# A change to a kernel

A Trainium2 kernel in Tile. Each change is traced through the code before it is run; then its result is given, and at the end why.

## The inputs

From the reference program:

~~~python
D_MODEL = 2048
BATCH = 1
SEQ = 256
DEPTH = 2
CHUNK = 64
N_A_LAYERS = DEPTH // 2
N_B_LAYERS = DEPTH - N_A_LAYERS
RWKV_HEAD = 64
RWKV_HEADS = D_MODEL // RWKV_HEAD
DECAY_LORA = 96
AAA_LORA = 96
MV_LORA = 64
GATE_LORA = 256
N_MIX = 6
LNX_EPS = 1e-5 * RWKV_HEAD
FOX_HEAD = 128
FOX_HEADS = D_MODEL // FOX_HEAD
Q_BLOCK = 128
D_FF = 4 * D_MODEL
RMS_EPS = 1e-6
kernel_name = "rwkv7_fox_yoco_hybrid"
_drawn_inputs = setup_inputs
def setup_inputs(seed: int = 0) -> dict:
    key = jax.random.key(seed)
    ks = iter(jax.random.split(key, 40))
    D = D_MODEL
    nrm = lambda shape, scale: jax.random.normal(next(ks), shape, jnp.float32) * scale
    unif = lambda shape, lo, hi: jax.random.uniform(next(ks), shape, jnp.float32, lo, hi)
    na, nb = N_A_LAYERS, N_B_LAYERS
    return {
        "x": nrm((BATCH, SEQ, D), 1.0),
        "mix_norm": 1.0 + nrm((DEPTH, D), 0.02),
        "ffn_norm": 1.0 + nrm((DEPTH, D), 0.02),
        "final_norm": 1.0 + nrm((D,), 0.02),
        "rwkv_x_mix": unif((na, N_MIX, D), 0.0, 1.0),
        "rwkv_w_rkv": nrm((na, 3, D, D), D ** -0.5),
        "rwkv_w0": unif((na, D), -6.0, -1.0),
        "rwkv_w1": nrm((na, D, DECAY_LORA), D ** -0.5),
        "rwkv_w2": nrm((na, DECAY_LORA, D), 0.5 * DECAY_LORA ** -0.5),
        "rwkv_a0": nrm((na, D), 0.1),
        "rwkv_a1": nrm((na, D, AAA_LORA), D ** -0.5),
        "rwkv_a2": nrm((na, AAA_LORA, D), AAA_LORA ** -0.5),
        "rwkv_v0": nrm((na - 1, D), 0.1),
        "rwkv_v1": nrm((na - 1, D, MV_LORA), D ** -0.5),
        "rwkv_v2": nrm((na - 1, MV_LORA, D), MV_LORA ** -0.5),
        "rwkv_g1": nrm((na, D, GATE_LORA), D ** -0.5),
        "rwkv_g2": nrm((na, GATE_LORA, D), GATE_LORA ** -0.5),
        "rwkv_k_k": 0.85 + nrm((na, D), 0.02),
        "rwkv_k_a": 1.0 + nrm((na, D), 0.02),
        "rwkv_r_k": nrm((na, RWKV_HEADS, RWKV_HEAD), 0.1),
        "rwkv_lnx_w": 1.0 + nrm((na, D), 0.02),
        "rwkv_lnx_b": nrm((na, D), 0.02),
        "rwkv_w_o": nrm((na, D, D), D ** -0.5),
        "kv_norm": 1.0 + nrm((D,), 0.02),
        "w_kvf": nrm((D, 2 * D + FOX_HEADS), D ** -0.5),
        "b_f": nrm((FOX_HEADS,), 0.1),
        "fox_w_q": nrm((nb, D, D), D ** -0.5),
        "fox_w_o": nrm((nb, D, D), D ** -0.5),
        "mlp_w_up": nrm((DEPTH, D, D_FF), D ** -0.5),
        "mlp_w_down": nrm((DEPTH, D_FF, D), D_FF ** -0.5),
    }
def setup_inputs(seed=0):
    import zlib
    import numpy as np
    out = dict(_drawn_inputs(seed))
    spreads = {}
    factors = {'final_norm': 25.468,
     'rwkv_w1': 4.344,
     'rwkv_w2': 4.286,
     'rwkv_k_k': 17.761,
     'rwkv_k_a': 4.313,
     'rwkv_lnx_w': 5.174,
     'rwkv_lnx_b': 4.873,
     'kv_norm': 16.942,
     'b_f': 2.721,
     'ffn_norm': 2.735}
    for name, (base, spread) in spreads.items():
        noise = np.random.default_rng([zlib.crc32(name.encode()), seed]).standard_normal(out[name].shape)
        drawn = base * np.exp(spread * noise) if base else spread * noise
        out[name] = __import__('jax').numpy.asarray(drawn.astype(out[name].dtype))
    for name, factor in factors.items():
        out[name] = (out[name] * factor).astype(out[name].dtype)
    return out
~~~

## The kernel

This version passes the check below. Parts that the changes do not touch are left out, as marked.

~~~python
import math
from contextlib import ExitStack
import numpy as np
import concourse.bass as bass
import concourse.tile as tile
from concourse import mybir
from concourse._compat import with_exitstack
F32 = mybir.dt.float32
F32R = mybir.dt.float32r
F16 = mybir.dt.float16
AF = mybir.ActivationFunctionType
ALU = mybir.AluOpType
PSUM = bass.MemoryType.PSUM
DRAM = bass.MemoryType.DRAM
P = 128
T = 256
D = 2048
KT = D // P
FF = 4 * D
CH = 64
NCH = T // CH
NPAIR = D // P
HEADS = 16
LN_EPS = 1e-5 * 64
RMS_EPS = 1e-6
CDEC = math.exp(-0.5)
NEG = -1.0e30
WK, WRAW, WSP = 4, 3, 3
# ... lines 29 to 35 stand in the diff
    for k, n in d.items():
        r[k] = (o, n)
        o += n
    return r, o
C32_OFF, C32_N = _offsets(C32)
C16_OFF, C16_N = _offsets(C16)
def shape_constants():
    p = np.arange(P)
    q = p % CH
# ... lines 45 to 51 stand in the diff
    c["scan"] = np.tile((np.arange(T) % CH != 0)[None, :], (P, 1))
    c["causal"] = np.where(p[None, :] <= p[:, None], 0.0, NEG)
    a32 = np.concatenate([np.asarray(c[k], np.float32) for k in C32], axis=1)
    e = {}
    for s in range(6):
        b = 1 << s
        m = half & (q[:, None] // (2 * b) == q[None, :] // (2 * b)) & (q[:, None] // b % 2 == 1) \
            & (q[None, :] // b % 2 == 0)
        f = np.eye(P) - m
        e[f"ib{s}"] = np.concatenate([f[0:CH, 0:CH], f[CH:P, CH:P]], axis=0)
        if s == 0:
            e["ib0t"] = np.concatenate([f[0:CH, 0:CH].T, f[CH:P, CH:P].T], axis=0)
    e["ids"] = np.concatenate([np.eye(CH), np.eye(CH)], axis=0)
    a16 = np.concatenate([np.asarray(e[k], np.float16) for k in C16], axis=1)
# ... lines 66 to 74 stand in the diff
}
SHARE_A = {"h": 3, "l": 3}
SHARE_B = {"h": 8, "l": 5}
PLAN_A = {
    "mr": (3.117, 3.255), "gk2": (2.804, 3.767), "prep5": (4.812, 5.199), "gk3": (3.779, 4.774), "gk0": (0.018, 1.0),
    "lw": (1.301, 1.351), "prep1": (2.24, 2.752), "prep7": (5.997, 6.874), "prep3": (3.133, 3.994),
    "prep6": (5.44, 5.729), "la": (-0.073, 0.944), "mv": (5.546, 6.186), "mk": (-0.011, 0.967),
    "prep0": (1.549, 2.333), "prep4": (3.923, 4.327), "prep2": (2.968, 3.282), "lg": (3.551, 4.149),
    "h": (-0.438, 0.641), "gate": (5.522, 6.28), "gk1": (2.069, 2.581), "inv0": (5.268, 6.426), "gr0": (3.9, 4.8),
    "gr1": (4.8, 5.5), "gr2": (5.5, 6.222), "gr3": (6.294, 6.9),
# ... lines 85 to 93 left out
AFTER = {"gate": ["lg"], "mv": [f"gk{g}" for g in range(4)], "mr": [],
         "wo2": ["rec5"], "wo3": ["rec5"], "wo0": ["wo2", "wo3"], "wo1": ["wo2", "wo3"]}
AFTER.update({f"prep{u}": [f"gk{u // 2}", "lw", "la"] for u in range(8)})
# ... lines 97 to 99 left out
def trunk_kernel(ctx: ExitStack, tc: tile.TileContext, xin, vecs, bfv, c32, c16, w_rkv, w1, w2, a1, a2, g1, g2,
                 w_o, w_kvf, fox_q, fox_o, w_up, w_down, out):
    nc = tc.nc
    mm = nc.tensor.matmul
    act = nc.scalar.activation
    V = nc.vector
    G = nc.gpsimd
    dma = nc.sync.dma_start
    ldma = nc.sync.dma_start
    sdma = nc.sync.dma_start
    nc.scalar.preload_act_table_set("natural_log_exp_and_others")
    cpool = ctx.enter_context(tc.tile_pool(name="const", bufs=1))
    wraw = ctx.enter_context(tc.tile_pool(name="wraw", bufs=4))
    wsp = ctx.enter_context(tc.tile_pool(name="wsp", bufs=5))
    big = ctx.enter_context(tc.tile_pool(name="big", bufs=1))
    psm = ctx.enter_context(tc.tile_pool(name="psm", bufs=4, space=PSUM))
    pss = ctx.enter_context(tc.tile_pool(name="pss", bufs=4, space=PSUM))
    dpool = ctx.enter_context(tc.tile_pool(name="scratch", bufs=1, space=DRAM))
    opA = big.tile([P, KT, 2, T], F32R, name="opA")
    opB = big.tile([P, KT, 2, T], F32R, name="opB")
# ... lines 120 to 126 stand in the diff
    dma(vec, vecs)
    k32 = cpool.tile([P, C32_N], F32, name="k32")
    dma(k32, c32)
    k16 = cpool.tile([P, C16_N], F16, name="k16")
    dma(k16, c16)
    bf = cpool.tile([HEADS, 1], F32, name="bf")
    dma(bf, bfv)
    ones = cpool.tile([P, P], F32, name="ones")
    G.memset(ones, 1.0)
    eps_r = cpool.tile([P, 1], F32, name="eps_r")
    G.memset(eps_r, RMS_EPS)
    eps_l = cpool.tile([P, 1], F32, name="eps_l")
    G.memset(eps_l, LN_EPS)
    negv = cpool.tile([P, 2 * KT], F32, name="negv")
    def C(n):
        o, m = (C32_OFF[n] if n in C32_OFF else C16_OFF[n])
        return (k32 if n in C32_OFF else k16)[:, o:o + m]
    def vcol(n, k):
        i = VIX[n] * KT + k
        return vec[:, i:i + 1]
    V.tensor_scalar(negv[:, 0:KT], vec[:, VIX["w0"] * KT:VIX["w0"] * KT + KT], -1.0, None, op0=ALU.mult)
    V.tensor_scalar(negv[:, KT:2 * KT], vec[:, VIX["a0"] * KT:VIX["a0"] * KT + KT], -1.0, None, op0=ALU.mult)
    def cp(n, o, i):
        if ENG[n] == "S":
            nc.scalar.copy(o, i)
        else:
            (V if ENG[n] == "V" else G).tensor_copy(o, i)
    def tt(n, o, a, b, op):
        (V if ENG[n] == "V" else G).tensor_tensor(o, a, b, op=op)
    def side(name):
        return pss.tile([P, 512], F32, tag="side", name=name)
    def bcast(ap, n):
        return ap[:, None, :].to_broadcast([ap.shape[0], n, ap.shape[1]])
    share = {"n": 0, "h": 0, "l": 0}
    def load_split(src, p, nk, n, per=1, wraw=wraw, wsp=wsp):
# ... lines 162 to 164 left out
        for k in range(0, nk, per):
# ... lines 166 to 172 left out
            (G if share["l"] and c % share["l"] == 0 else V).tensor_tensor(
# ... lines 174 to 176 left out
    def mm3(ps, wh, wl, xh, xl, first, last, bank_first=True):
        mm(ps, wh, xh, start=first and bank_first, stop=False, skip_group_check=True)
        mm(ps, wh, xl, start=False, stop=False, skip_group_check=True)
        mm(ps, wl, xh, start=False, stop=last, skip_group_check=True)
    def gemm_steps(w, col, xh, xl, evac, ks=None, ps=None, ready=None):
        ks = list(range(KT)) if ks is None else list(ks)
# ... lines 183 to 185 left out
        if fresh:
            ps += [psm.tile([P, 2, T], F32, tag="mm", name="mm") for _ in range(2)]
        for k0 in ks[::2]:
            hl = load_split(w[k0 * P:(k0 + 2) * P, col:col + 512].rearrange("(k p) n -> p k n", p=P), P, 2, 512)
            for kk in range(2):
                k = k0 + kk
                assert ready is None or ready(k)
                h, lo = hl[kk]
                for m in range(4):
                    mm3(ps[m // 2][:, m % 2, :], h[:, m * P:(m + 1) * P], lo[:, m * P:(m + 1) * P],
                        xh[:, k, :], xl[:, k, :], k == ks[0] and fresh, k == KT - 1, m % 2 == 0)
                yield
# ... lines 198 to 201 left out
    def gemm_wide(w, col, x, name, pool, wpools, evac):
        wide["n"] += 1
        ps = [(psm if wide["n"] % 2 else pss).tile([P, 512], F32, tag="mm" if wide["n"] % 2 else "side", name="mmw")
              for _ in range(4)]
        for k0 in range(0, KT, WK):
            hl = load_split(w[k0 * P:(k0 + WK) * P, col:col + 512].rearrange("(k p) n -> p k n", p=P), P, WK, 512, 2,
                            *wpools)
            for kk in range(WK):
                k = k0 + kk
                h, lo = hl[kk]
                for m in range(4):
                    mm(ps[m], h[:, m * P:(m + 1) * P], x[:, k].rearrange("p h t -> p (h t)"), start=k == 0, stop=False,
                       skip_group_check=True)
                    mm(ps[m][:, 0:T], lo[:, m * P:(m + 1) * P], x[:, k, 0, :], start=False, stop=k == KT - 1,
                       skip_group_check=True)
# ... lines 217 to 223 left out
        for _ in gemm_steps(*args, **kw):
            pass
    def play(plan, streams, finished):
        order = sorted((b + (e - b) * (j + 0.5) / (streams[n][1] + 1), i, n)
                       for i, (n, (b, e)) in enumerate(plan.items()) for j in range(streams[n][1] + 1))
        for _, _, n in order:
            if n not in finished:
                assert all(m in finished for m in AFTER.get(n, ())), n
                if next(streams[n][0], finished) is finished:
                    finished.add(n)
# ... lines 234 to 243 left out
    def chain(*gens):
        for g in gens:
            yield from g
    class Norm:
# ... lines 248 to 251 left out
        def add(self, kp, last=False):
            xs = xT[:, 2 * kp:2 * kp + 2, :]
            if last:
                self.tail.append(self.pool.tile([P, 2, T], F32, tag="nsq", name="nsq"))
                act(self.tail[-1], xs, AF.Square)
            elif self.first:
                act(self.acc, xs, AF.Square)
                self.first = False
            else:
                sq = self.pool.tile([P, 2, T], F32, tag="nsq", name="nsq")
                act(sq, xs, AF.Square)
                G.tensor_tensor(self.acc, self.acc, sq, op=ALU.add)
        def ln(self):
            ps = side("nps")[:, 0:T]
            parts = [self.acc[:, 0, :], self.acc[:, 1, :]]
            if self.tail:
                a, b = self.tail
                V.tensor_tensor(a, a, b, op=ALU.add)
                V.tensor_tensor(a[:, 0, :], a[:, 0, :], a[:, 1, :], op=ALU.add)
                parts.append(a[:, 0, :])
            for j, t in enumerate(parts):
                mm(ps, ones, t, start=j == 0, stop=j == len(parts) - 1)
            self.l = self.pool.tile([P, T], F32, tag="nln", name="nln")
            act(self.l, ps, AF.Ln, bias=eps_r, scale=1.0 / D)
        def power(self, e, tag, scale=None):
            r = self.pool.tile([P, T], F32, tag=tag, name=tag)
            act(r, self.l, AF.Exp, scale=e)
            if scale is not None:
                V.tensor_scalar(r, r, scale, None, op0=ALU.mult)
            return r
    def operand(gain, kp, oh, ol):
        for k in (2 * kp, 2 * kp + 1):
            act(oh[:, k, :], xT[:, k, :], AF.Copy, scale=vcol(gain, k))
            V.scalar_tensor_tensor(ol[:, k, :], xT[:, k, :], vcol(gain, k), oh[:, k, :].bitcast(F32),
                                   op0=ALU.mult, op1=ALU.subtract)
    def split(src, oh, ol, gp=False):
        nc.scalar.copy(oh, src)
        (G if gp else V).tensor_tensor(ol, src, oh.bitcast(F32), op=ALU.subtract)
    def mlp(layer, norm, pool, wpools, a, b, final):
        r2 = None
        for c in range(FF // D):
            for g in range(4):
                def up_evac(i, t, g=g):
                    act(t, t, AF.Relu)
                    s = pool.tile([P, 2, T], F32, tag="ms", name="ms", bufs=3)
                    G.tensor_tensor(s, t, t, op=ALU.mult)
                    k = 4 * g + 2 * i
                    split(s, b[:, k:k + 2, 0, :], b[:, k:k + 2, 1, :])
# ... lines 300 to 303 left out
            for g in range(4):
                def down_evac(i, t, g=g, c=c):
                    k = 4 * g + 2 * i
                    V.tensor_tensor(t, t, bcast(r2, 2), op=ALU.mult)
                    xs = xT[:, k:k + 2, :]
                    end = c == FF // D - 1
                    (V if end and g == 3 else G).tensor_tensor(xs, xs, t, op=ALU.add)
                    if end:
                        final(2 * g + i)
                gemm_wide(w_down[layer, c * D:(c + 1) * D, :], g * 512, b, "mt", pool, wpools, down_evac)
    HA, HB = slice(0, 64), slice(64, 128)
# ... lines 315 to 323 stand in the diff
    def c3(t):
        return t.rearrange("p (c t) -> p c t", c=NCH)
    def c8(t):
        if len(t.shape) == 3:
            return t.rearrange("p q (c t) -> p (q c) t", c=NCH)
        return t.rearrange("p q c t -> p (q c) t")
    evpool = ctx.enter_context(tc.tile_pool(name="evac", bufs=2))
    def evac_copy(t, b, ps):
        cp(f"ev{b}", t, ps)
    def spill_evac(dst, g):
        def ev(b, ps):
            t = evpool.tile([P, 2, T], F32, tag="ev", name="ev")
            evac_copy(t, b, ps)
            sdma(dst[2 * g + b], fl(t))
        return ev
    ipctx, ppctx = ExitStack(), ExitStack()
    ip = ipctx.enter_context(tc.tile_pool(name="inv", bufs=1, reuse_waits="tile"))
    pp = ppctx.enter_context(tc.tile_pool(name="proj", bufs=1, reuse_waits="tile"))
    hT = pp.tile([P, KT, T + 1], F32, name="hT")
    dT = xT
    G.memset(hT[:, :, 0:1], 0.0)
    gh = pp.tile([P, 2, T], F32, name="gh")
    rs = gh[:, 0, :]
# ... lines 347 to 356 stand in the diff
    def on(n):
        return lambda k: k % MIX[n][0] < MIX[n][1]
    def h_d(k):
        V.scalar_tensor_tensor(hT[:, k, 1:], xT[:, k, :], vcol("mix0", k), rs, op0=ALU.mult, op1=ALU.mult)
        (V if on("h")(k) else G).tensor_tensor(dT[:, k, :], hT[:, k, 0:T], hT[:, k, 1:], op=ALU.subtract)
    def h_steps():
        for k in range(KT):
            h_d(k)
            mixed["h"] = k + 1
            yield
    def mix(n, k, fast):
        assert k < mixed["h"]
        xs = pp.tile([P, T], F32, tag="xs", name="xs", bufs=3)
        if fast:
            V.scalar_tensor_tensor(xs, dT[:, k, :], vcol(f"xm{n}", k), hT[:, k, 1:], op0=ALU.mult, op1=ALU.add)
        else:
            act(xs, dT[:, k, :], AF.Copy, scale=vcol(f"xm{n}", k))
            G.tensor_tensor(xs, xs, hT[:, k, 1:], op=ALU.add)
        return xs
    def mix_steps(n, oh, ol, fast):
        for k in range(KT):
            split(mix(n, k, fast(k)), oh[:, k, :], ol[:, k, :], ENG["mixl"] == "G")
            mixed[n] = k + 1
            yield
    def lora_in(n, w, rank, nk, fast, done):
        nm = (rank + P - 1) // P
        ps = side("lps").rearrange("p (m t) -> p m t", m=2)
        for k0 in range(0, KT, nk):
            raw = wraw.tile([P, nk, rank], F32, tag="wr", name="wr")
            dma(raw, w[k0 * P:(k0 + nk) * P, :].rearrange("(k p) n -> p k n", p=P))
            for kk in range(nk):
                k = k0 + kk
                xs = mix(n, k, fast(k))
                for m in range(nm):
                    c0, c1 = m * P, min(rank, (m + 1) * P)
                    mm(ps[0:c1 - c0, m, :], raw[:, kk, c0:c1], xs, start=k == 0 and m == 0, stop=k == KT - 1,
                       skip_group_check=True)
                yield
        done(ps)
    def sigmoid_tail(o, e):
        act(e, e, AF.Ln, bias=ones[0:e.shape[0], 0:1])
        act(o, e, AF.Exp, scale=-1.0)
    th = pp.tile([96, T], F32, name="th")
    ah = pp.tile([96, T], F32, name="ah")
    def w_done(ps):
        act(th, ps[0:96, 0, :], AF.Exp, scale=-2.0)
        sigmoid_tail(th, th)
        V.tensor_scalar(th, th, 2.0, -1.0, op0=ALU.mult, op1=ALU.add)
    def a_done(ps):
        nc.scalar.copy(ah, ps[0:96, 0, :])
    def g_done(ps):
        act(gh, ps, AF.Exp, scale=-1.0)
        sigmoid_tail(gh, gh)
    def gate_steps():
        for g in range(4):
            raw = wraw.tile([P, 2, 512], F32, tag="wr", name="wr")
            dma(raw, g2[:, 512 * g:512 * g + 512].rearrange("(k p) n -> p k n", p=P))
            ev = spill_evac(s_g, g)
            for b in range(2):
                ps = psm.tile([P, 2, T], F32, tag="mm", name="mmg")
                for m in range(2):
                    c = (2 * b + m) * P
                    for kk in range(2):
                        mm(ps[:, m, :], raw[:, kk, c:c + P], gh[:, kk, :], start=kk == 0 and m == 0, stop=kk == 1,
                           skip_group_check=True)
                ev(b, ps)
                yield
    onesr = cpool.tile([P, P], F32R, name="onesr")
    V.tensor_copy(onesr, C("onesbd"))
    def head_sum(name, pool, x):
        h = pool.tile([P, 2 * T], F32R, tag="hsh", name="hsh", bufs=1)
        lo = pool.tile([P, 2 * T], F32R, tag="hsl", name="hsl", bufs=1)
        cp(name + "h", h, fl(x))
        tt(name + "l", lo, fl(x), h.bitcast(F32), ALU.subtract)
        ps = side(name)
        mm(ps, onesr, h, start=True, stop=False)
        mm(ps, onesr, lo, start=False, stop=True)
        return ps
    kraw = {}
    def k_evac(g):
        def ev(b, ps):
            t = pp.tile([P, 2, T], F32, tag="kr", name="kr", bufs=4)
# ... lines 439 to 443 left out
    def prep_steps(u):
        p0 = 2 * u
        if u % 2 == 0:
            g = u // 2
            for n, w in (("w", w2), ("a", a2)):
                wa[n] = pp.tile([96, 512], F32, tag=f"{n}2", name=f"{n}2", bufs=1)
                dma(wa[n], w[:, 512 * g:512 * g + 512])
        def tmp(tag, bufs=1):
            return pp.tile([P, 2, T], F32, tag=tag, name=tag, bufs=bufs)
        cs, a = tmp("cs"), tmp("ka")
        kr = kraw[u]
        kk, sq = tmp("kkk"), tmp("ksq")
        for q in range(2):
            act(kk[:, q, :], kr[:, q, :], AF.Copy, scale=vcol("kk", p0 + q))
        act(sq, kk, AF.Square)
        ss = head_sum("kss", pp, sq)
        V.tensor_scalar(fl(sq), ss, 1e-24, None, op0=ALU.max)
        yield
        for w, x, bias, dst in ((wa["w"], th, 0, cs), (wa["a"], ah, KT, a)):
            ps = side("lo2").rearrange("p (m t) -> p m t", m=2)
            for m in range(2):
                c = (2 * (u % 2) + m) * P
                mm(ps[:, m, :], w[:, c:c + P], x, start=m == 0, stop=True, skip_group_check=True)
            for m in range(2):
                i = bias + p0 + m
                act(dst[:, m, :], ps[:, m, :], AF.Exp, scale=-1.0, bias=negv[:, i:i + 1])
            sigmoid_tail(dst, dst)
            yield
        act(sq, sq, AF.Ln)
        act(sq, sq, AF.Exp, scale=-0.5)
        tt("kkn", kk, kk, sq, ALU.mult)
        for m in range(2):
            V.tensor_tensor_scan(cs[:, m, :], C("scan"), cs[:, m, :], 0.0, op0=ALU.mult, op1=ALU.add)
        yield
        e1 = pp.tile([P, 2 * NCH, CH + 1], F32, tag="ke", name="ke")
        G.memset(e1[:, :, 0:1], 1.0)
        act(e1[:, :, 1:CH + 1], c8(cs), AF.Exp, scale=-CDEC)
        cp("wcc", WC[:, p0:p0 + 2, :], e1[:, :, CH].rearrange("p (q c) -> p q c", q=2))
        sdma(s_e3[u].rearrange("p (c t) -> p c t", t=CH), e1[:, :, 1:CH + 1])
        e2 = cs
        act(e2, cs, AF.Exp, scale=CDEC)
        k2 = tmp("kk2")
        for q in range(2):
            V.tensor_scalar(k2[:, q, :], a[:, q, :], -1.0, vcol("ka", p0 + q), op0=ALU.add, op1=ALU.mult)
        V.scalar_tensor_tensor(k2, k2, 1.0, kr, op0=ALU.add, op1=ALU.mult)
        sdma(s_k2[u], fl(k2))
        yield
        at = sq
# ... lines 492 to 501 stand in the diff
        def t16(tag, bufs=2):
            return ip.tile([P, 8, CH], F16, tag=tag, name=tag, bufs=bufs)
        def quad(ps, lhs, rhs, start=True):
            for c in range(8):
                for hs in (HA, HB):
                    mm(ps[hs, c, :], lhs[hs, c, :], rhs[hs, c, :] if len(rhs.shape) == 3 else rhs[hs], start=start,
                       stop=True, skip_group_check=True)
        def prod(lhs, rhs, name):
            ps = side(name).rearrange("p (c t) -> p c t", t=CH)
# ... lines 511 to 535 stand in the diff
        cl, chh, X, Y = t16("cl"), t16("chh"), t16("X"), t16("Y")
        tt("chh", chh, bh, bcast(C("ids"), 8), ALU.add)
        V.tensor_tensor(X, prod(chh, C("ids"), "i0"), bcast(C("ib0"), 8), op=ALU.mult)
        tt("y0", Y, chh, bcast(C("ib0t"), 8), ALU.mult)
        yield
        tt("cl", cl, cn, bh, ALU.subtract)
        for s in range(1, 6):
            t1 = t16("t1")
            V.tensor_tensor(t1, prod(chh, X, "i1"), bcast(C(f"ib{s}"), 8), op=ALU.mult)
            yield
            xp, yp = prod(Y, t1, "i2"), prod(t1, Y, "i3")
            X, Y = t16("X"), t16("Y")
            cp("xc", X, xp)
            cp("yc", Y, yp)
            yield
        ps = side("i4").rearrange("p (c t) -> p c t", t=CH)
        for c in range(8):
            for first, lhs in ((True, chh), (False, cl)):
                for hs in (HA, HB):
                    mm(ps[hs, c, :], lhs[hs, c, :], X[hs, c, :], start=first, stop=not first, skip_group_check=True)
        t1 = t16("t1")
        V.tensor_tensor(t1, bcast(C("ids"), 8), ps, op=ALU.subtract)
        yield
        ps = prod(t1, Y, "i5")
        Yf = ip.tile([P, 8, CH], F32, tag="cn", name="Yf", bufs=2)
# ... lines 561 to 567 stand in the diff
        return gemm_steps(w_rkv[0], 512 * g, opAH, opAL, spill_evac(s_r, g), ready=lambda k: k < mixed[0])
    def gv(g):
        return gemm_steps(w_rkv[2], 512 * g, opBH, opBL, spill_evac(s_v, g), ready=lambda k: k < mixed[2])
    streams = {"h": (h_steps(), KT), "mk": (mix_steps(1, opBH, opBL, on("k")), KT), "mr": (mix_steps(0, opAH, opAL, on("r")), KT),
               "mv": (mix_steps(2, opBH, opBL, on("v")), KT), "lw": (lora_in(3, w1, 96, 8, on("w"), w_done), KT),
               "la": (lora_in(4, a1, 96, 8, on("a"), a_done), KT), "lg": (lora_in(5, g1, 256, 4, on("g"), g_done), KT),
               "gate": (gate_steps(), 8)}
    for g in range(4):
        streams[f"gk{g}"], streams[f"gr{g}"], streams[f"gv{g}"] = (gk(g), KT), (gr(g), KT), (gv(g), KT)
    for u in range(U):
        streams[f"prep{u}"], streams[f"inv{u}"] = (prep_steps(u), PREP), (inv_steps(u), INV)
    share.update(SHARE_A)
    play(PLAN_A, streams, finished)
# ... lines 581 to 693 stand in the diff
        V.tensor_scalar(st, st, 1.0 / 64, None, op0=ALU.mult)
        tt("ctr", y3, y3, st[:, :, None].to_broadcast([P, 8, CH]), ALU.subtract)
        sq = rp.tile([P, 8, CH], F32, tag="hsh", name="ysq", bufs=1)
        act(sq, y3, AF.Square)
        var = rp.tile([P, 8], F32, tag="var", name="var")
        V.tensor_reduce(var, sq, axis=mybir.AxisListType.X, op=ALU.add)
# ... lines 700 to 724 stand in the diff
            xr = mp.tile([P, 2, T], F32, tag="mt", name="xr", bufs=3)
            ldma(xr, xsrc[:, 2 * kp:2 * kp + 2, :])
            if g >= 2:
                part = mp.tile([P, 2, T], F32, tag="ms", name="part", bufs=3)
                ldma(fl(part), s_p[kp])
                G.tensor_tensor(xr, xr, part, op=ALU.add)
            V.tensor_tensor(xT[:, 2 * kp:2 * kp + 2, :], ps, xr, op=ALU.add)
            norm.add(kp)
            operand("ffn0", kp, opBH, opBL)
        return o_evac
    po = [[], []]
    for u in range(U):
        streams[f"rec{u}"] = (rec_steps(u), REC)
    for i in range(2):
        streams[f"wo{i}"] = (gemm_steps(w_o, 512 * i, opAH, opAL, None, range(0, 12), po[i]), 12)
        streams[f"wo{2 + i}"] = (gemm_steps(w_o, 1024 + 512 * i, opAH, opAL, spill_evac(s_p, 2 + i), range(0, 12)), 12)
# ... lines 741 to 748 left out
    def after0(kp):
        norm2.add(kp)
        operand("kvn", kp, opBH, opBL)
    with tc.tile_pool(name="mraw0", bufs=WRAW, reuse_waits="tile") as mr, \
            tc.tile_pool(name="msp0", bufs=WSP, reuse_waits="tile") as ms, \
            tc.tile_pool(name="mlp0", bufs=2, reuse_waits="tile") as mp:
        for g in range(4):
            gemm_group(w_o, 512 * g, opAH, opAL, o_evac_for(g), range(12, 16), po[g] if g < 2 else None)
# ... lines 757 to 759 left out
    with tc.tile_pool(name="fox", bufs=2, reuse_waits="tile") as fp:
# ... lines 761 to 763 left out
        hl = load_split(w_kvf[:, 2 * D:2 * D + HEADS].rearrange("(k p) n -> p k n", p=P), P, KT, HEADS, KT)
        zp = side("zp")[0:HEADS, 0:T]
        for k in range(KT):
            mm3(zp, *hl[k], opBH[:, k, :], opBL[:, k, :], k == 0, k == KT - 1)
# ... lines 768 to 771 left out
        V.tensor_tensor(z, zp, rkv[0:HEADS, :], op=ALU.mult)
        V.tensor_scalar(z, z, bf, None, op0=ALU.add)
        V.tensor_scalar(za, z, -1.0, None, op0=ALU.mult)
        V.tensor_tensor(za, z, za, op=ALU.max)
        act(za, za, AF.Exp, scale=-1.0)
        act(za, za, AF.Ln, bias=ones[0:HEADS, 0:1])
        V.scalar_tensor_tensor(z, z, 0.0, za, op0=ALU.min, op1=ALU.subtract)
        V.memset(za, 1.0)
        cum = fp.tile([HEADS, T], F32, name="cum", bufs=1)
        V.tensor_tensor_scan(cum, za, z, 0.0, op0=ALU.mult, op1=ALU.add)
        ctp = side("ctp")
        for b in range(2):
            nc.tensor.transpose(ctp[:, b * HEADS:(b + 1) * HEADS], cum[:, b * P:(b + 1) * P],
                                C("ident")[0:HEADS, 0:HEADS])
        V.tensor_copy(cT.rearrange("p b h -> p (b h)"), ctp[:, 0:2 * HEADS])
        dma(s_c, cum)
        for g in range(4):
            def k_ev(b, ps, g=g):
                m = 4 * g + 2 * b
                V.tensor_tensor(kT[:, m:m + 2, :], ps, bcast(rkv, 2), op=ALU.mult)
            gemm_group(w_kvf, 512 * g, opBH, opBL, k_ev)
        rT = fp.tile([P, 2], F32, name="rT", bufs=1)
        rps = side("rT")
        for i in range(2):
            nc.tensor.transpose(rps[:, i * P:(i + 1) * P], rkv[:, i * P:(i + 1) * P], C("ident"))
        V.tensor_copy(rT, rps.rearrange("p (i n) -> p i n", n=P)[:, 0:2, 0])
        for g in range(4):
            ps = [psm.tile([P, 512], F32, tag="mm", name="mmv") for _ in range(2)]
            for k0 in range(0, KT, 2):
                c = D + 512 * g
                hl = load_split(w_kvf[k0 * P:(k0 + 2) * P, c:c + 512].rearrange("(k p) n -> p k n", p=P), P, 2, 512)
                for kk in range(2):
                    k = k0 + kk
                    for i in range(2):
                        t = slice(i * P, (i + 1) * P)
                        mm(ps[i], opBH[:, k, t], hl[kk][0], start=k == 0, stop=False)
                        mm(ps[i], opBL[:, k, t], hl[kk][0], start=False, stop=False)
                        mm(ps[i], opBH[:, k, t], hl[kk][1], start=False, stop=k == KT - 1)
            act(vS[:, 0, 4 * g:4 * g + 4, :], ps[0].rearrange("p (h d) -> p h d", d=P), AF.Copy, scale=rT[:, 0:1])
            V.tensor_scalar(vS[:, 1, 4 * g:4 * g + 4, :], ps[1].rearrange("p (h d) -> p h d", d=P), rT[:, 1:2], None,
                            op0=ALU.mult)
            for k in range(2 * g, 2 * g + 2):
                operand("mix1", k, opAH, opAL)
        rq = norm2.power(-0.5, "nrq", 128 ** -0.5)
        def head_steps(h):
# ... lines 817 to 819 left out
            G.tensor_tensor(csb[:, 0:P], csb[:, P:2 * P], C("causal"), op=ALU.subtract)
            G.tensor_tensor(csb[:, 2 * P:3 * P], csb[:, 2 * P:3 * P], C("causal"), op=ALU.subtract)
            sp = side("sp")
# ... lines 823 to 843 left out
                nc.tensor.transpose(tp[:, i * P:(i + 1) * P], lg[:, i * P:(i + 1) * P], C("ident"))
# ... lines 845 to 874 left out
        for g in range(4):
            def fo_evac(b, ps, g=g):
                kp = 2 * g + b
                xs = xT[:, 2 * kp:2 * kp + 2, :]
# ... lines 879 to 886 left out
    with tc.tile_pool(name="mlp1", bufs=2, reuse_waits="tile") as mp, \
            tc.tile_pool(name="mraw1", bufs=WRAW, reuse_waits="tile") as mr, \
            tc.tile_pool(name="msp1", bufs=WSP, reuse_waits="tile") as ms:
# ... lines 890 to 897 left out
        for kp in range(KT // 2):
            xs = xT[:, 2 * kp:2 * kp + 2, :]
# ... lines 900 to 945 left out
~~~

## The check

Each version is built for the chip and then run in the instruction-level simulator with its race detector on. The run must end, and the outputs must be finite and agree with the reference within bounds. A version can fail by a data race, a semaphore race, a deadlock, NaN or inf, wrong values, a read of memory that it has not written, or a refusal by the build. The simulator fills memory that was never written with NaN and refuses most reads of bytes that still belong to an earlier tile. Tile gives a tile its slot at its first write; tiles of one tag take their slots in the order in which the code first writes them, while other ready work may be reordered; a deadlock over slots is found when the kernel is built.

## Change 1, to the kernel above

~~~diff
--- before.py
+++ after.py
@@ -29,7 +29,7 @@
 VEC = ["mix0", "mix1", "ffn0", "ffn1", "fin", "kvn", "xm0", "xm1", "xm2", "xm3", "xm4", "xm5",
        "w0", "a0", "kk", "ka", "rk", "lnw", "lnb"]
 VIX = {n: i for i, n in enumerate(VEC)}
-C32 = {"ident": 128, "mle": 64, "mlt": 64, "nmlt": 64, "onesbd": 128, "scan": 256, "causal": 128}
+C32 = {"ident": 128, "mle": 64, "mgt": 64, "nmlt": 64, "onesbd": 128, "scan": 256, "causal": 128}
 C16 = {"ib0t": 64, "ids": 64, "ib0": 64, "ib1": 64, "ib2": 64, "ib3": 64, "ib4": 64, "ib5": 64}
 def _offsets(d):
     o, r = 0, {}
@@ -45,7 +45,7 @@
     c = {}
     c["ident"] = np.eye(P)
     c["mle"] = (q[:, None] <= np.arange(CH)[None, :])
-    c["mlt"] = (q[:, None] < np.arange(CH)[None, :])
+    c["mgt"] = (q[:, None] > np.arange(CH)[None, :])
     c["nmlt"] = -(q[:, None] < np.arange(CH)[None, :]).astype(np.float32)
     half = (p[:, None] // CH == p[None, :] // CH)
     c["onesbd"] = half
@@ -66,9 +66,9 @@
     return np.ascontiguousarray(a32), np.ascontiguousarray(a16)
 ENG = {
     "kssh": "S", "kssl": "V", "bsh": "S", "bsl": "V", "ev0": "S", "ev1": "V", "mixl": "V", "kkn": "G", "wcc": "G",
-    "kka": "V", "bka": "G", "bkb": "V", "bh": "S", "chh": "V", "cl": "G", "y0": "G", "yc": "S", "xc": "S", "ra": "G",
-    "vt": "S", "bks": "G", "bkt": "S", "sw": "V", "zt": "V", "ua": "S", "ub": "S", "yt": "V", "ctr": "V", "yea": "G",
-    "yeb": "V", "ybv": "V", "ygt": "G",
+    "kka": "V", "bka": "G", "bkb": "V", "bh": "S", "chh": "V", "cl": "G", "y0": "G", "yc": "S", "xc": "S", "ra": "V", "dg": "V", "at": "S", "pa": "S", "pz": "S", "bt": "S", "kt": "S", "u0": "S", "s0": "S", "y0": "S", "yn": "V",
+    "vt": "S", "ctr": "V",
+    "ybv": "V", "ygt": "G",
 }
 MIX = {
     "h": (2, 0), "k": (2, 2), "r": (2, 2), "v": (3, 1), "w": (3, 3), "a": (2, 0), "g": (3, 3),
@@ -120,7 +120,7 @@
     opAH, opAL, opBH, opBL = opA[:, :, 0, :], opA[:, :, 1, :], opB[:, :, 0, :], opB[:, :, 1, :]
     xT = big.tile([P, KT, T], F32, name="xT")
     xsrc = xin.rearrange("(k p) t -> p k t", p=P)
-    XG = ((0, 5), (5, 10), (10, 14), (14, 16))
+    XG = ((0, 4), (4, 8), (8, 12), (12, 16))
     for k0, k1 in XG:
         dma(xT[:, k0:k1, :], xsrc[:, k0:k1, :])
     vec = cpool.tile([P, len(VEC) * KT], F32, name="vec")
@@ -315,9 +315,8 @@
     U = NPAIR // 2
     def scratch(name, w=2 * T):
         return dpool.tile([U, P, w], F32, name=name)
-    s_r, s_v, s_g, s_k2, s_e3, s_at, s_y, s_zk, s_p = (scratch(f"s_{n}")
-                                                 for n in ("r", "v", "g", "k2", "e3", "at", "y", "zk", "p"))
-    s_bk = scratch("s_bk", 2 * NCH * P)
+    s_r, s_v, s_g, s_k2, s_e3, s_at, s_b, s_k, s_y, s_p = (
+        scratch(f"s_{n}") for n in ("r", "v", "g", "k2", "e3", "at", "b", "k", "y", "p"))
     WC = cpool.tile([P, NPAIR, NCH], F32, name="WC")
     def fl(t):
         return t.rearrange("p a b -> p (a b)") if len(t.shape) == 3 else t.rearrange("p a b c -> p (a b c)")
@@ -347,10 +346,12 @@
     ps = side("hps")[:, 0:T]
     for i, (k0, k1) in enumerate(XG):
         sq = hT[:, k0:k1, 1:]
-        act(sq, xT[:, k0:k1, :], AF.Square)
-        part = pp.tile([P, T], F32, tag="xs", name="part", bufs=3)
-        V.tensor_reduce(part, sq.rearrange("p k t -> p t k"), axis=mybir.AxisListType.X, op=ALU.add)
-        mm(ps, ones, part, start=i == 0, stop=i == 3)
+        if i % 2 == 0:
+            act(sq, xT[:, k0:k1, :], AF.Square)
+        else:
+            V.tensor_tensor(sq, xT[:, k0:k1, :], xT[:, k0:k1, :], op=ALU.mult)
+        for k in range(k0, k1):
+            mm(ps, ones, hT[:, k, 1:], start=k == 0, stop=k == KT - 1)
     act(rs, ps, AF.Ln, bias=eps_r, scale=1.0 / D)
     act(rs, rs, AF.Exp, scale=-0.5)
     mixed = {"h": 0, 0: 0, 1: 0, 2: 0}
@@ -492,10 +493,10 @@
         V.scalar_tensor_tensor(c8(at), c8(kk), -1.0, e1[:, :, 0:CH], op0=ALU.mult, op1=ALU.mult)
         sdma(s_at[u], fl(at))
         tt("kka", kk, kk, a, ALU.mult)
-        bk = pp.tile([P, 2, NCH, P], F32, tag="bk", name="bk")
-        tt("bka", c8(bk[:, :, :, 64:128]), c8(k2), c8(e2), ALU.mult)
-        tt("bkb", c8(bk[:, :, :, 0:64]), c8(kk), c8(e2), ALU.mult)
-        sdma(s_bk[u], fl(bk))
+        for n, x, dst in (("bkb", kk, s_b), ("bka", k2, s_k)):
+            t = tmp("bk", 2)
+            tt(n, t, x, e2, ALU.mult)
+            sdma(dst[u], fl(t))
         yield
     PREP = 6
     def inv_steps(u):
@@ -511,25 +512,14 @@
             quad(ps, lhs, rhs)
             return ps
         AT = ip.tile([P, 8, CH], F32, tag="AT", name="AT")
-        BK = ip.tile([P, 8, P], F32, tag="BKi", name="BKi")
+        Bt = ip.tile([P, 8, CH], F32, tag="Bt", name="Bt")
         ldma(AT.rearrange("p c t -> p (c t)"), s_at[u])
-        ldma(BK.rearrange("p c t -> p (c t)"), s_bk[u])
-        yield
-        gb = side("g1b").rearrange("p (c t) -> p c t", t=CH)
-        gk = side("g1k").rearrange("p (c t) -> p c t", t=CH)
-        for c in range(8):
-            for hs in (HA, HB):
-                mm(gb[hs, c, :], BK[hs, c, 0:64], AT[hs, c, :], start=True, stop=True, skip_group_check=True)
-            for hs, ho in ((HA, HB), (HB, HA)):
-                mm(gk[ho, c, :], BK[hs, c, 64:128], AT[hs, c, :], start=True, stop=True, skip_group_check=True)
-            if c == 3:
-                yield
+        ldma(Bt.rearrange("p c t -> p (c t)"), s_b[u])
+        yield
+        ga = side("g1").rearrange("p (c t) -> p c t", t=CH)
+        quad(ga, Bt, AT)
         cn = ip.tile([P, 8, CH], F32, tag="cn", name="cn", bufs=2)
-        V.tensor_tensor(cn, gb, bcast(C("nmlt"), 8), op=ALU.mult)
-        yield
-        zk = ip.tile([P, 8, CH], F32, tag="zk", name="zk")
-        V.tensor_tensor(zk, gk, bcast(C("mlt"), 8), op=ALU.mult)
-        sdma(s_zk[u], zk.rearrange("p c t -> p (c t)"))
+        V.tensor_tensor(cn, ga, bcast(C("nmlt"), 8), op=ALU.mult)
         bh = t16("bh")
         cp("bh", bh, cn)
         yield
@@ -561,7 +551,7 @@
         V.tensor_tensor(Yf, Y, ps, op=ALU.add)
         sdma(s_y[u], Yf.rearrange("p c t -> p (c t)"))
         yield
-    INV = 17
+    INV = 15
     def gk(g):
         return gemm_steps(w_rkv[1], 512 * g, opBH, opBL, k_evac(g), ready=lambda k: k < mixed[1])
     def gr(g):
@@ -581,113 +571,118 @@
     ppctx.close()
     rpctx = ExitStack()
     rp = rpctx.enter_context(tc.tile_pool(name="rec", bufs=2, reuse_waits="tile"))
-    ye = rp.tile([P, 8, P], F32, name="ye", bufs=1)
-    G.memset(ye, 0.0)
     def rec_steps(u):
         p0 = 2 * u
-        RA = xT[:, 8 * (u % 2):8 * (u % 2) + 8, :].rearrange("p (q c) t -> p q c t", q=2)
-        BK = rp.tile([P, 2, NCH, P], F32, tag="BK", name="BK", bufs=1)
-        L2 = rp.tile([P, 2, NCH, T], F32, tag="L2", name="L2", bufs=1)
-        Yf = rp.tile([P, 2, NCH, CH], F32, tag="yf", name="yf", bufs=2)
-        Tt = rp.tile([P, 2, NCH, 2, CH], F32, tag="Tt", name="Tt", bufs=2)
+        I2 = ((HA, HB, C("ident")[HA, 0:64]), (HB, HA, C("ident")[HB, 64:128]))
+        def t64(name, bufs=2):
+            return rp.tile([P, 8, CH], F32, tag=name, name=name, bufs=bufs)
+        def c64(name):
+            return side(name).rearrange("p (c t) -> p c t", t=CH)
         def ld(tag, s, bufs=1):
             t = rp.tile([P, 2, T], F32, tag=tag, name=tag, bufs=bufs)
             ldma(fl(t), s[u])
             return t
-        ve = rp.tile([P, 2 * T + CH], F32, tag="v", name="v", bufs=1)
-        v = ve[:, CH:]
-        ldma(v, s_v[u])
-        ldma(ve[:, 0:CH], s_v[u][:, 2 * T - CH:])
-        bks = s_bk[u].rearrange("p (c x y) -> p c x y", x=2, y=CH)
-        ldma(c8(BK[HA]), bks[HA].rearrange("p c x y -> p c (x y)"))
+        def q(dst, lhs, rhs, start=True):
+            mm(dst, lhs, rhs, start=start, stop=True, skip_group_check=True)
+        mats = xT[:, 8 * (u % 2):8 * (u % 2) + 8, :].rearrange("p (x c) t -> p x (c t)", x=4)
+        mats = mats.rearrange("p x (c t) -> p x c t", t=CH)
+        bT, kT_, gb, gk = (mats[:, i] for i in range(4))
+        a8, b8, k8, yf = (c8(ld(n, s)) for n, s in (("a", s_at), ("b", s_b), ("k", s_k), ("yf", s_y)))
+        v = ld("v", s_v)
+        r, e3, k2 = ld("r", s_r), ld("e3", s_e3), ld("k2", s_k2)
+        gt = ld("gt", s_g)
+        yield
+        ra, dg = t64("ra"), t64("dg")
+        tt("ra", ra, c8(r), c8(e3), ALU.mult)
+        tt("dg", dg, bcast(C("ids"), 8), WC[:, p0:p0 + 2, :].rearrange("p q c -> p (q c)")[:, :, None]
+           .to_broadcast([P, 8, CH]), ALU.mult)
+        zp, ap = c64("zkt"), c64("at")
+        for c in range(8):
+            for hs, _, i in I2:
+                q(zp[hs, c, :], a8[hs, c, :], k8[hs, c, :])
+                q(ap[hs, c, :], a8[hs, c, :], i)
+        zkT, aT = t64("zkT", 1), t64("aT", 1)
+        V.tensor_tensor(zkT, zp, bcast(C("mgt"), 8), op=ALU.mult)
+        cp("at", aT, ap)
+        yield
+        ap, zp = c64("pa"), c64("pz")
+        for c in range(8):
+            for hs, ho, _ in I2:
+                q(ap[hs, c, :], aT[hs, c, :], yf[hs, c, :])
+                q(zp[ho, c, :], zkT[hs, c, :], yf[hs, c, :])
+        aY, zY = t64("aY"), t64("zY")
+        cp("pa", aY, ap)
+        cp("pz", zY, zp)
+        yield
+        vp, gbp, gkp = c64("vt"), c64("g2b"), c64("g2k")
+        v8, vT = c8(v), t64("vT")
+        for c in range(8):
+            for hs, ho, i in I2:
+                q(vp[ho, c, :], v8[hs, c, :], i)
+        cp("vt", vT, vp)
+        for c in range(8):
+            for hs, ho, _ in I2:
+                q(gbp[hs, c, :], b8[hs, c, :], ra[hs, c, :])
+                q(gkp[ho, c, :], k8[hs, c, :], ra[hs, c, :])
+        V.tensor_tensor(gb, gbp, bcast(C("mle"), 8), op=ALU.mult)
+        V.tensor_tensor(gk, gkp, bcast(C("mle"), 8), op=ALU.mult)
+        yield
+        bp, kp = c64("bt"), c64("kt")
+        for c in range(8):
+            for hs, ho, _ in I2:
+                q(bp[hs, c, :], b8[hs, c, :], dg[hs, c, :])
+                q(kp[ho, c, :], k8[hs, c, :], dg[hs, c, :])
+        cp("bt", bT, bp)
+        cp("kt", kT_, kp)
+        yield
         for i in range(2):
-            ldma(c8(BK[HB, :, :, i * CH:(i + 1) * CH]), bks[HB, :, 1 - i, :])
-        r, e3, k2 = ld("r", s_r), ld("e3", s_e3), ld("k2", s_k2)
-        sat, szk = (s[u].rearrange("p (c t) -> p c t", t=CH) for s in (s_at, s_zk))
-        ldma(c8(RA)[HA, :, 0:64], sat[HA])
-        ldma(c8(RA)[HB, :, 0:64], szk[HB])
-        ldma(c8(RA)[HA, :, 192:256], szk[HA])
-        ldma(c8(RA)[HB, :, 192:256], sat[HB])
-        ldma(fl(Yf), s_y[u])
-        gt = ld("gt", s_g)
-        if u < 2:
-            G.memset(c8(RA[HA, :, :, 128:192]), 0.0)
-            G.memset(c8(RA[HB, :, :, 64:128]), 0.0)
-        G.memset(Tt[HA, :, 0, 0, :], 0.0)
-        G.memset(Tt[HB, :, 0, 1, :], 0.0)
-        yield
-        tt("ra", c8(RA[HA, :, :, 64:128]), c8(r[HA]), c8(e3[HA]), ALU.mult)
-        tt("ra", c8(RA[HB, :, :, 128:192]), c8(r[HB]), c8(e3[HB]), ALU.mult)
-        Tf = Tt.rearrange("p q c h n -> p (q c) h n")
-        for q in range(2):
-            vt = c3(side("vt"))
-            for c in range(NCH):
-                w = (4 * q + c) * CH
-                nc.tensor.transpose(vt[:, c, :], ve[:, w:w + 2 * CH], C("ident"))
-            cp("vt", Tt[HB, q, :, 0, :], vt[HB, :, 0:64])
-            if q == 0:
-                cp("vt", Tf[HA, 0:3, 1, :], vt[HA, 1:4, 64:128])
-                cp("vt", Tf[HA, 7, 1, :], vt[HA, 0, 64:128])
-            else:
-                cp("vt", Tf[HA, 3:7, 1, :], vt[HA, :, 64:128])
-            yield
-        ga, gb = (side(n).rearrange("p (c t) -> p c t", t=CH) for n in ("g2a", "g2b"))
-        B8, R8, L8 = c8(BK), c8(RA), c8(L2)
+            V.scalar_tensor_tensor(k2[:, i, :], r[:, i, :], vcol("rk", p0 + i), k2[:, i, :], op0=ALU.mult, op1=ALU.mult)
+        bs = head_sum("bs", rp, k2)
+        bv = rp.tile([P, 2 * T], F32, tag="bv", name="bv", bufs=2)
+        V.tensor_tensor(bv, bs, fl(v), op=ALU.mult)
+        yield
+        u0p, s0p, y0p = c64("u0"), c64("s0"), c64("y0")
         for c in range(8):
-            mm(ga[:, c, :], B8[HA, c, :], R8[HA, c, 64:128], start=True, stop=True, skip_group_check=True)
-            mm(gb[:, c, :], B8[HB, c, :], R8[HB, c, 128:192], start=True, stop=True, skip_group_check=True)
-        V.tensor_tensor(L8[:, :, 64:128], ga, bcast(C("mle"), 8), op=ALU.mult)
-        yield
-        V.tensor_tensor(L8[:, :, 128:192], gb, bcast(C("mle"), 8), op=ALU.mult)
-        for q in range(2):
-            tt("bks", BK[:, q], BK[:, q], WC[:, p0 + q, :, None].to_broadcast([P, NCH, P]), ALU.mult)
-        yield
-        for q in range(2):
-            bkt = c3(side("bkt"))
-            for c in range(NCH):
-                nc.tensor.transpose(bkt[:, c, :], BK[:, q, c, :], C("ident"))
-            cp("bkt", L2[:, q].rearrange("p c (x y) -> p c x y", x=4)[:, :, 0::3, :],
-                           bkt.rearrange("p c (x y) -> p c x y", x=2))
-            yield
-        for q in range(2):
-            V.scalar_tensor_tensor(k2[:, q, :], r[:, q, :], vcol("rk", p0 + q), k2[:, q, :], op0=ALU.mult, op1=ALU.mult)
-        bs = head_sum("bs", rp, k2)
-        bv = rp.tile([P, 2, T], F32, tag="bv", name="bv", bufs=1)
-        V.tensor_tensor(fl(bv), bs, v, op=ALU.mult)
-        yield
-        yt = rp.tile([P, 2, NCH, CH], F32, tag="yt", name="yt", bufs=1)
-        def halves(dst, lhs, ca, cb, start):
-            for q in range(2):
-                for h, col in ((0, ca), (1, cb)):
-                    hs = HA if (col // CH) % 2 == 0 else HB
-                    mm(dst[hs, q, :], lhs[:, q, c, col:col + CH], Tt[:, q, c, h, :], start=start and q == 0,
-                       stop=True, skip_group_check=True)
+            for hs, ho, _ in I2:
+                for dst, lhs in ((u0p, zY), (s0p, kT_), (y0p, gk)):
+                    q(dst[hs, c, :], lhs[ho, c, :], vT[ho, c, :])
+        U, s0, y0 = t64("U"), t64("s0", 1), t64("y0", 1)
+        cp("u0", U, u0p)
+        cp("s0", s0, s0p)
+        cp("y0", y0, y0p)
+        yield
+        S = t64("S")
         for c in range(NCH):
-            zt = rp.tile([P, 2, CH], F32, tag="zt", name="zt", bufs=2)
-            bank = side("zyus").rearrange("p (x q n) -> p x q n", x=4, q=2)
-            zp, yp, up, sp = (bank[:, i] for i in range(4))
-            halves(zp, RA, 0, 192, True)
-            halves(yp, RA, 64, 128, False)
-            if c < NCH - 1:
-                sw = rp.tile([P, 2, P], F32, tag="sw", name="sw", bufs=1)
-                tt("sw", sw, Tt[:, :, c].rearrange("p q h v -> p q (h v)"),
-                   WC[:, p0:p0 + 2, c:c + 1].to_broadcast([P, 2, P]), ALU.mult)
-            cp("zt", zt, zp)
-            yield
-            for q in range(2):
-                for hs in (HA, HB):
-                    mm(up[hs, q, :], Yf[hs, q, c, :], zt[hs, q, :], start=False, stop=True, skip_group_check=True)
-            cp("ua", Tt[HA, :, c, 0, :], up[HA])
-            cp("ub", Tt[HB, :, c, 1, :], up[HB])
-            yield
-            if c < NCH - 1:
-                halves(sp, L2, 0, 192, False)
-            halves(yp, L2, 64, 128, False)
-            if c < NCH - 1:
-                for h, hs in enumerate((HA, HB)):
-                    V.tensor_tensor(Tt[hs, :, c + 1, h, :], sp[hs], sw[hs, :, 64 * h:64 * h + 64], op=ALU.add)
-            cp("yt", yt[:, :, c, :], yp)
-            yield
+            last = c == NCH - 1
+            bank = side("us")[:, 0:256].rearrange("p (x q n) -> p x q n", x=2, q=2)
+            up, sp = bank[:, 0], bank[:, 1]
+            U2, S2, s2 = (t.rearrange("p (q c) n -> p q c n", q=2) for t in (U, S, s0))
+            if c:
+                for j in range(2):
+                    for hs, _, _ in I2:
+                        q(up[hs, j, :], aY[hs, 4 * j + c, :], S[hs, 4 * j + c, :], j == 0)
+                V.tensor_tensor(U2[:, :, c, :], up, U2[:, :, c, :], op=ALU.add)
+                if not last:
+                    for j in range(2):
+                        for hs, _, _ in I2:
+                            q(sp[hs, j, :], dg[hs, 4 * j + c, :], S[hs, 4 * j + c, :], False)
+                yield
+            if not last:
+                for j in range(2):
+                    for hs, _, _ in I2:
+                        q(sp[hs, j, :], bT[hs, 4 * j + c, :], U[hs, 4 * j + c, :], not c and j == 0)
+                V.tensor_tensor(S2[:, :, c + 1, :], sp, s2[:, :, c, :], op=ALU.add)
+                yield
+        yp = c64("yps")
+        for c in range(8):
+            for hs, _, _ in I2:
+                q(yp[hs, c, :], gb[hs, c, :], U[hs, c, :])
+            if c % 4:
+                for hs, _, _ in I2:
+                    q(yp[hs, c, :], ra[hs, c, :], S[hs, c, :], False)
+        yt = rp.tile([P, 2, NCH, CH], F32, tag="yt", name="yt", bufs=2)
+        V.tensor_tensor(yt.rearrange("p q c v -> p (q c) v"), yp, y0, op=ALU.add)
+        yield
         y3 = yt.rearrange("p q c v -> p (q c) v")
         st = rp.tile([P, 8], F32, tag="st", name="st")
         V.tensor_reduce(st, y3, axis=mybir.AxisListType.X, op=ALU.add)
@@ -700,25 +695,22 @@
         yield
         act(var, var, AF.Ln, bias=eps_l, scale=1.0 / 64)
         act(var, var, AF.Exp, scale=-0.5)
-        vb = var[:, :, None].to_broadcast([P, 8, CH])
-        tt("yea", ye[HB, :, 0:64], y3[HB], vb[HB], ALU.mult)
-        tt("yeb", ye[HA, :, 64:128], y3[HA], vb[HA], ALU.mult)
-        yield
-        for q in range(2):
-            p = p0 + q
-            yp = c3(side("yp"))
-            for c in range(NCH):
-                nc.tensor.transpose(yp[:, c, :], ye[:, 4 * q + c, :], C("ident"))
-            y = rp.tile([P, NCH, CH], F32, tag="y", name="y", bufs=2)
-            lw, lb = vcol("lnw", p), vcol("lnb", p)
-            act(y[HA], yp[HA, :, 64:128], AF.Identity, scale=lw[HA], bias=lb[HA])
-            act(y[HB], yp[HB, :, 0:64], AF.Identity, scale=lw[HB], bias=lb[HB])
-            yf = y.rearrange("p c t -> p (c t)")
-            tt("ybv", yf, yf, bv[:, q, :], ALU.add)
-            tt("ygt", yf, yf, gt[:, q, :], ALU.mult)
-            split(yf, opAH[:, p, :], opAL[:, p, :])
-            yield
-    REC = 24
+        tt("yn", y3, y3, var[:, :, None].to_broadcast([P, 8, CH]), ALU.mult)
+        yield
+        yp = c64("yp")
+        for c in range(8):
+            for hs, _, i in I2:
+                q(yp[hs, c, :], y3[hs, c, :], i)
+        y = rp.tile([P, 2, T], F32, tag="y", name="y", bufs=1)
+        for j in range(2):
+            act(y[:, j, :], yp[:, 4 * j:4 * j + 4, :].rearrange("p c t -> p (c t)"), AF.Identity,
+                scale=vcol("lnw", p0 + j), bias=vcol("lnb", p0 + j))
+        tt("ybv", fl(y), fl(y), bv, ALU.add)
+        yield
+        tt("ygt", fl(y), fl(y), fl(gt), ALU.mult)
+        split(y, opAH[:, p0:p0 + 2, :], opAL[:, p0:p0 + 2, :])
+        yield
+    REC = 19
     def o_evac_for(g):
         def o_evac(b, ps):
             kp = 2 * g + b
~~~

### Trace

1. Hunks in order.
- C32: "mlt" becomes "mgt", same width of 64. The mask is now `q > column`.
- ENG: new names added, some removed, and "y0" now stands twice.
- XG: four groups of 4 blocks.
- Scratch: s_zk and s_bk go; s_b and s_k come, [8,128,512] in DRAM.
- hps: 16 `ones` matmuls instead of 4 reduces.
- prep: tag "bk", 2 slots of 2048 B, replaces one of 4096 B.
- inv: Bt replaces BKi, zk goes, INV is 15.
- rec: rewritten. Touches the rp pool tags, xT through `mats`, and pss "side" banks. REC is 19.
- Tail: "yn", transposes by matmul, one y tile.

2. Does the duplicate "y0" break an engine choice? The last entry wins, "S". `tt("y0", Y, chh, ...)` picks V only for "V", so it goes to G, on SBUF operands. `cp("y0", y0, y0p)` goes to ScalarE, which may read PSUM. "at", "pa", "pz", "bt", "kt", "u0", "s0" are "S" with PSUM sources. "bka" and "ygt" on G touch SBUF only. All are legal.

3. hps: k runs 0..15, start at k=0 and stop at k=15, with `hT[:, k, 1:]` written by ACT for groups 0 and 2 and by V for groups 1 and 3. Each group is written before its matmuls. h_d overwrites hT later, ordered by tile dependencies. Closed.

4. prep: s_b gets kk*e2 after `tt("kka", ...)`, s_k gets k2*e2. inv loads s_b[u] as Bt, and `quad(ga, Bt, AT)` gives [s,t], masked with -(s<t), as before. Yields of inv: load 1, bh 2, y0 3, loop 10 gives 13, i4 14, end 15. INV = 15 agrees.

5. Algebra of rec. The old form is u = Yf.T (A.T S + zk.T v). New zkT = a8.T k8 is [t,s] with t>s, the transpose of the old mask. aT = a8.T, so ap = aT.T yf = a8 yf, and u's state part is aY.T S. zY = zkT.T yf is [s,t'], and u0 = zY.T vT. For head hs, zY, vT, kT_ and gk are in ho, and `q(dst[hs, c, :], lhs[ho, c, :], vT[ho, c, :])` reads those halves. bT, gb, U and S are in hs. The ident blocks [HA,0:64] and [HB,64:128] are both identities. dg is diag(WC), which gives the decay of S and the scaled b and k transposes. This is consistent.

6. PSUM bits in "us". At c=0, sp j=0 uses start and clears the bank in both halves; j=1 lands with clear bits and overwrites. At c=1, up j=0 starts, up j=1 and both sp slices overwrite, and then bT.T U adds onto set bits. At c=3 only up is written and read. In yps, each c starts and its ra.T S add follows directly, before the next start. S is skipped where c%4 is 0, and S2[.., 0] is never read. The PSUM page of the Trainium skill says a write without `first_mm` adds where the bit is set and overwrites where clear, which closes this.

7. Row tiles: within each of zp, gkp, vp, kp, u0p, s0p, y0p, one output half always comes from one row half. yp, up and sp use hs to hs. No two row tiles share a bank and quadrant.

8. Count of rec yields: load 1, at 2, aY 3, g2 4, bt 5, bv 6, u0 7, then 1+2+2+1 gives 13, yt 14, var 15, yn 16, ybv 17, end 18. REC is 19. `play` makes 20 slots; the 19th call finishes the generator, and the last slot is skipped by `if n not in finished`. Harmless.

9. xT shared by u and u+2: do gb writes of u+2 come before the reads of u? The old last RA read is at slot 17.5/25 = 0.70 of the interval, and the u+2 write at 0.5/25. Now the last read is at 13.5/20 = 0.675 and the first write at 3.5/20. With the same plan intervals both move the safe way. Closed relative to the old order; PLAN_B itself is left out.

10. Space. Is ip still open beside rp? After `play(PLAN_A, ...)` the next lines are `ppctx.close()`, `rpctx = ExitStack()` and the rec pool. No ipctx close stands between, and ip was opened below pp. So ip and rp are live together.

11. rp, new, bytes per partition:
- a, b, k, yf, v, r, e3, k2, gt: 9 x 2048 = 18432.
- ra, dg, aY, zY, vT, U, S with 2 slots: 7 x 4096 = 28672.
- zkT, aT, s0, y0: 8192.
- bv and yt with 2 slots: 8192.
- hsh, hsl: 4096. y: 2048. st and var: at least 128 with padding.
- Sum 69760.
Old: ye 4096, BK 4096, L2 8192, yf 4096, Tt 8192, v 2304, four loads 8192, bv 2048, yt 2048, zt 1024, sw 1024, hsh/hsl 4096, y 2048, small 128 = 51584. Growth is 18176.

12. ip, new: bh, cl, chh, X, Y, t1 at 2 x 1024 each = 12288; cn 4096; AT 2048; Bt 2048. Sum 20480. Old 24576. Net growth of the phase is 14080.

13. Base: opA 32768, opB 32768, xT 16384 = 81920. const: vec 1216, k32 832 x 4 = 3328, k16 1024, ones 512, onesr 512, WC 256, negv 128, small about 100 = 7076. wraw: [P,2,512] fp32, 4 slots = 16384. evac 4096. Together 109476. wsp has 5 slots; the tile lines of load_split are left out, but each k returns an h and an l of 512 fp32-wide columns, so 5 x 4096 = 20480 if each has its own tag or both share one tile. Base 129956.

14. Totals: new 129956 + 69760 + 20480 = 220196. The SBUF page of the Trainium skill gives 224 KiB less 16 KiB of descriptor scratch, about 208 KiB = 212992. The excess is 7204. Old phase: 129956 + 51584 + 24576 = 206116, fits with 6876 left, less than the growth of 14080.

15. Cross-check of the base with the first phase of the passing code. pp: hT 16448, gh 2048, xs 3072, th and ah 2048, hsh/hsl 4096, kr 8192, w2/a2 4096, cs/ka/kkk/ksq 8192, ke 2080, kk2 2048, bk 4096 = 56416. With old ip and base: 210948, under 212992 by 2044. The base estimate is compatible with the passing version. If h and l shared one 5-slot tag of 2048 B, wsp would be 10240 and the new total 209956, which fits; that is the remaining doubt.

16. Slots of "side": a "us" bank needs no further side tile for its release, and v's last reader (slot 6) precedes the next unit's vt (slot 4) unless units start within 2/20 of an interval. The old BK already needed 3/25. No cycle found.

17. Weighing: dataflow, PSUM bits, engines and counts close. The rec pool with ip open exceeds the partition by about 7 KB, on every schedule and met while building. The forecast is a refusal for space, with the hidden wsp tags as the uncertainty.

Verdict before the run: the build refuses it (chance of passing: 27 in 100).

### Result

The version was refused by the build.

~~~text
ValueError: Not enough space for pool "rec" with 68.125 kb per partition, max_allocated=0 in MemoryType.SB. There was 60.9375 kb per partition left
  Pool allocated at kernel.py:573
  line 935, in kernel: build(nc, arrays)
  line 929, in build: trunk_kernel(tc, *args)
~~~

## Trying a fix

Steps 11 to 14 already found this fault. Step 11's sum of 69760 bytes is the message's 68.125 kb for pool "rec", against 60.9375 kb left beside the open inv pool. The lack is 7360 bytes; four 2048-byte second slots give 8192. U, S, vT and yt are chosen for their short lives.

~~~diff
--- before.py
+++ after.py
@@ -616,5 +616,5 @@
         yield
         vp, gbp, gkp = c64("vt"), c64("g2b"), c64("g2k")
-        v8, vT = c8(v), t64("vT")
+        v8, vT = c8(v), t64("vT", 1)
         for c in range(8):
             for hs, ho, i in I2:
@@ -647,10 +647,10 @@
                 for dst, lhs in ((u0p, zY), (s0p, kT_), (y0p, gk)):
                     q(dst[hs, c, :], lhs[ho, c, :], vT[ho, c, :])
-        U, s0, y0 = t64("U"), t64("s0", 1), t64("y0", 1)
+        U, s0, y0 = t64("U", 1), t64("s0", 1), t64("y0", 1)
         cp("u0", U, u0p)
         cp("s0", s0, s0p)
         cp("y0", y0, y0p)
         yield
-        S = t64("S")
+        S = t64("S", 1)
         for c in range(NCH):
             last = c == NCH - 1
@@ -681,5 +681,5 @@
                 for hs, _, _ in I2:
                     q(yp[hs, c, :], ra[hs, c, :], S[hs, c, :], False)
-        yt = rp.tile([P, 2, NCH, CH], F32, tag="yt", name="yt", bufs=2)
+        yt = rp.tile([P, 2, NCH, CH], F32, tag="yt", name="yt", bufs=1)
         V.tensor_tensor(yt.rearrange("p q c v -> p (q c) v"), yp, y0, op=ALU.add)
         yield
~~~

The pool falls to 61568 bytes, 60.125 kb, which fits under 60.9375 kb. Each of the four tags has one tile per unit, so a single slot only makes a unit wait for the previous one. U and S are last read before the one-slot y0 is, and vT follows the one-slot v closely. The risk is a cycle with the four side banks if units overlap strongly, or a second fault in the rewritten recurrence that the refusal hid. Chance of passing: 77 in 100.

The patched version passed the check.

The pass confirms that four second slots suffice: the pool builds, no cycle over slots arises, and no second fault shows in the simulator; the patched version was not run on a chip. Memory is really given up, so the fault is cured. Lost is the overlap of adjacent units on `U`, `S`, `vT` and `yt`. `aY`, `zY`, `ra`, `dg` and `bv` keep two slots; cutting four of them would free the same bytes, but no run here tried it. How far units overlap is set by `PLAN_B`, which is left out, so that no slot cycle arises rests on the run and not on the printed lines.

## Why change 1 failed

A pool must fit into what every pool still open at that line leaves of the partition. Here "inv" is still open, because only `ppctx.close()` precedes the rec pool. The old rec pool took 51584 B and had 6720 B spare. The rewrite adds 18176 B to it, and "inv" shrinks by only 4096 B, so the net growth of 14080 B exceeds that slack.

On a chip. The build refuses this version, so no program exists and nothing reaches a chip.

The trace in hindsight. Steps 10 to 14 decided it. The result settles step 15's doubt: with wsp at 10240 B the pool would have fitted, so the guess of 20480 B, made over left-out `load_split` lines, holds.

Step 14 is false in "The excess is 7204": it is 7360. Its "6876 left" is likewise 6720. Step 15's "by 2044" is false by 156 B (it is 1888), and its "209956" still fits.

Step 9 leaned on the left-out PLAN_B. The patched version builds and passes, which bears out that order for the check.

To carry over. When a rewrite changes the tiles of a pool or their slots, add up the pool in bytes together with every pool still open at that line, and compare the net growth with the slack of the passing version.
